# A change to a kernel

A Trainium2 kernel in raw Bass. Each change is traced through the code before it is run; then its result is given, and at the end why.

## The inputs

From the reference program:

~~~python
D_MODEL = 1024
BATCH = 1
SEQ = 512
DEPTH = 2
N_EVEN = (DEPTH + 1) // 2
N_ODD = DEPTH // 2
QBLK = 128
EPS = 1e-6
MASK_VALUE = -1e30
A_WIDTH = D_MODEL // 2
A_HEAD_DIM = 64
A_HEADS = A_WIDTH // (2 * A_HEAD_DIM)
B_WIDTH = D_MODEL - A_WIDTH
POOL_WINDOWS = (2, 4, 8, 16)
B_GROUPS = len(POOL_WINDOWS)
B_GROUP_DIM = B_WIDTH // B_GROUPS
AB_IN = 3 * A_WIDTH + B_WIDTH
C_HEAD_DIM = 64
C_Q_HEADS = D_MODEL // C_HEAD_DIM
C_KV_HEADS = 2
C_GROUP = C_Q_HEADS // C_KV_HEADS
C_WINDOW = 128
C_IN = (C_Q_HEADS + 2 * C_KV_HEADS) * C_HEAD_DIM
D_FF = 2816
CONV_W = 3
DEPTH_2 = 1
HEAD_DIM = 64
SSD_HEADS = 16
SSD_GROUPS = 2
SSD_STATE = 128
SSD_CONV = 4
SSD_CHUNK = 128
SSD_WIDTH = SSD_HEADS * HEAD_DIM
SSD_BC_WIDTH = SSD_GROUPS * SSD_STATE
SSD_XBC_WIDTH = SSD_WIDTH + 2 * SSD_BC_WIDTH
FOX_HEADS = 16
FOX_WIDTH = FOX_HEADS * HEAD_DIM
Q_BLOCK = 128
MIX_WIDTH = SSD_WIDTH + FOX_WIDTH
FFN_CONV = 3
NORM_EPS = 1e-6
Z_END = SSD_WIDTH
XBC_END = Z_END + SSD_XBC_WIDTH
def setup_inputs(seed=0):
    out = dict(first_inputs(seed))
    for name, value in second_inputs(seed + 1).items():
        if name != "x":
            out[name + "_2"] = value
    return out
def setup_inputs(seed=0):
    import zlib
    import numpy as np
    out = dict(_drawn_inputs(seed))
    spreads = {}
    factors = {'a_q_norm': 4.448,
     'a_k_norm': 5.637,
     'a_sub_norm': 4.216,
     'c_norm': 7.07,
     'c_q_norm': 8.0,
     'c_k_norm': 8.0,
     'f_norm': 2.944,
     'f_conv_b': 2.929,
     'norm_mix_w_2': 4.262,
     'ssd_conv_b_2': 21.406,
     'ssd_norm_w_2': 35.686,
     'fox_q_norm_w_2': 32.381,
     'fox_k_norm_w_2': 27.299,
     'norm_ffn_w_2': 17.483,
     'ffn_conv_b_2': 18.109,
     'c_sinks': 8.0,
     'ssd_d_2': 64.0}
    for name, (base, spread) in spreads.items():
        noise = np.random.default_rng([zlib.crc32(name.encode()), seed]).standard_normal(out[name].shape)
        drawn = base * np.exp(spread * noise) if base else spread * noise
        out[name] = jnp.asarray(drawn.astype(out[name].dtype))
    for name, factor in factors.items():
        out[name] = (out[name] * factor).astype(out[name].dtype)
    return out
~~~

## The kernel

This version passes the check below. Parts that the changes do not touch are left out, as marked.

~~~python
from contextlib import ExitStack
import concourse.bass as bass
from concourse import mybir
F32 = mybir.dt.float32
F32R = mybir.dt.float32r
BF16 = mybir.dt.bfloat16
ALU = mybir.AluOpType
ACT = mybir.ActivationFunctionType
P = 128
T = 512
D = 1024
DC = D // P
# ... lines 13 to 47 left out
PHASES = [
# ... lines 49 to 54 left out
    ("F2_U0", 12, 8, 2), ("F2_D0", 8, 12, 1), ("F2_U1", 10, 8, 2), ("F2_D1", 8, 10, 1),
# ... lines 56 to 106 left out
def slab_columns(a, i):
    s = a + 2 * i if isinstance(i, int) else a
# ... lines 109 to 119 left out
def blocks_program(nc, weights, xt, params, consts, scratch, out):
    with ExitStack() as ctx:
        def sem(name):
            return ctx.enter_context(nc.semaphore(name))
        place = [-(-nc.sbuf_base // 32) * 32]
        def at(name, cols, dt=F32, offset=None):
            off = place[0] if offset is None else offset
            t = nc.alloc_sbuf_tensor_at(name, [P, cols], dt, offset=off)
            if offset is None:
                place[0] += -(-cols * 4 // 32) * 32
            return t
        x = at("x", DC * T)
        xn_hi, xn_lo = at("xn_hi", DC * T, F32R), at("xn_lo", DC * T, F32R)
        mix_at = place[0]
        mix_hi, mix_lo = at("mix_hi", DC * T, F32R), at("mix_lo", DC * T, F32R)
# ... lines 135 to 161 left out
        psum = ctx.enter_context(nc.psum_tensor("banks", [P, 8, T], F32))
        def chunk(t, c, lo=0, hi=T):
            return t[:, bass.ds(c * T + lo, hi - lo)]
# ... lines 165 to 176 left out
        sq_q, sq_k, sq_o = chunk(tn, 0), chunk(tn, 1), chunk(tn, 2)
        sq_high, sq_rest = [chunk(more_r, 1), chunk(more_r, 2)], [chunk(tn_r, 0), chunk(tn_r, 1)]
        A_SPLIT, C_SPLIT, X_SPLIT = (4, 5), (3, 5, 6, 8), tuple(range(4, 16))
        sub_rs = chunk(more, 0)
        neg_max, row_sum, row_inv = small[:, 0:8], small[:, 8:16], small[:, 16:24]
        lam_s, lam_e, neg_lam, sub_g = small[:, 24:26], small[:, 26:28], small[:, 28:29], small[:, 29:30]
        qg = small[:, 30:33]
        neg_sink = small[:, 34:50]
        consts_in, masks_in = sem("consts_in"), sem("masks_in")
        gains_in, params_in, late_params_in = sem("gains_in"), sem("params_in"), sem("late_params_in")
        raw_first, hi_first, lo_first = [sem(f"raw_first{q}") for q in range(4)], sem("hi_first"), sem("lo_first")
        h_scaled = sem("h_scaled")
        x_in = [sem(f"x_in{q}") for q in range(5)]
        sq_second, hi_half = sem("sq_second"), sem("hi_half")
        raw_in = [sem("raw_in0"), sem("raw_in1")]
        hi_done, lo_done = sem("hi_done"), sem("lo_done")
        mm_done = sem("mm_done")
        banks_read = sem("banks_read")
        x_added, sq_done, sq_summed = sem("x_added"), sem("sq_done"), sem("sq_summed")
        stat_done, rs_ready = sem("stat_done"), sem("rs_ready")
        t_hi, xn_ready = sem("t_hi"), sem("xn_ready")
        conv_init, conv_done = sem("conv_init"), sem("conv_done")
        silu_done, prod_done, hid_hi_done, hid_lo_done = sem("silu_done"), sem("prod_done"), sem("hid_hi_done"), sem("hid_lo_done")
        act_self, dve_self = sem("act_self"), sem("dve_self")
        setup_done, lam_sum, lam_exp = sem("setup_done"), sem("lam_sum"), sem("lam_exp")
        pair_ready = sem("pair_ready")
        d_high, d_rest, c_high, c_rest = sem("d_high"), sem("d_rest"), sem("c_high"), sem("c_rest")
        f_high, f_rest = sem("f_high"), sem("f_rest")
        d_sq, d_stat, d_rs, d_qk = sem("d_sq"), sem("d_stat"), sem("d_rs"), sem("d_qk")
        d_turned_v, d_v = sem("d_turned_v"), sem("d_v")
        d_scored, d_max, d_exp, d_fin = sem("d_scored"), sem("d_max"), sem("d_exp"), sem("d_fin")
        d_pt, d_copied, d_pv, d_out = sem("d_pt"), sem("d_copied"), sem("d_pv"), sem("d_out")
        pooled_done, pool_mm, pool_high, pool_low = sem("pooled_done"), sem("pool_mm"), sem("pool_high"), sem("pool_low")
        sub_sq, sub_stat, sub_done, sub_scaled = sem("sub_sq"), sem("sub_stat"), sem("sub_done"), sem("sub_scaled")
        sub_high, sub_low, sub_last = sem("sub_high"), sem("sub_low"), sem("sub_last")
        cum_in = [sem("cum_in0"), sem("cum_in1")]
        x_scaled_in = sem("x_scaled_in")
        x_init, x_taps, x_silu, z_silu = sem("x_init"), sem("x_taps"), sem("x_silu"), sem("z_silu")
        dtf_ready, dtf_exp, cs_ready, cs_stored = sem("dtf_ready"), sem("dtf_exp"), sem("cs_ready"), sem("cs_stored")
        a_exp = sem("a_exp")
        turned, taken = sem("turned"), sem("taken")
        decays = sem("decays")
        cb_done, cb_taken = sem("cb_done"), sem("cb_taken")
        xd_ready, st_done, st_taken = sem("xd_ready"), sem("st_done"), sem("st_taken")
        acs_in = [sem("acs_in0"), sem("acs_in1")]
# ... lines 222 to 228 stand in the diff
        x_spilled = [sem("x_spilled0"), sem("x_spilled1")]
        f_in = [sem("f_in0"), sem("f_in1")]
        f_cum = [sem("f_cum0"), sem("f_cum1")]
        f_sq, f_stat, f_rs, f_qk = sem("f_sq"), sem("f_stat"), sem("f_rs"), sem("f_qk")
        f_turned_v, f_v = sem("f_turned_v"), sem("f_v")
        f_scored, f_max, f_exp, f_fin = sem("f_scored"), sem("f_max"), sem("f_exp"), sem("f_fin")
        f_pt, f_copied, f_pv, f_hi, f_out = sem("f_pt"), sem("f_copied"), sem("f_pv"), sem("f_hi"), sem("f_out")
        c_sq, c_stat, c_rs, c_qk = sem("c_sq"), sem("c_stat"), sem("c_rs"), sem("c_qk")
        c_turned_v, c_v = sem("c_turned_v"), sem("c_v")
        c_scored, c_max, c_exp, c_fin = sem("c_scored"), sem("c_max"), sem("c_exp"), sem("c_fin")
        c_pt, c_copied, c_pv, c_hi, c_out = sem("c_pt"), sem("c_copied"), sem("c_pv"), sem("c_hi"), sem("c_out")
        class Self:
            def __init__(self, eng, s):
                self.eng, self.s, self.n = eng, s, 0
            def mark(self, ins):
                ins.then_inc(self.s, 1)
                self.n = self.n + 1
            def wait(self):
                self.eng.wait_ge(self.s, self.n)
            def loop(self, n, body, per, head=0, tail=0):
                at = []
                def counted(i):
                    if not (isinstance(i, int) and i < head):
                        if not at:
                            at.append(self.n)
                        self.n = at[0] - head * per + i * per
                    body(i)
                    if isinstance(i, int) and head <= i < n - tail:
                        assert self.n == at[0] + (i + 1 - head) * per, (self.n, per)
                pairs(self.eng, n, counted, head, tail)
                if not tail:
                    self.n = at[0] + (n - head) * per
        run_sum, soft = chunk(att, 0), chunk(att, 1)
        raw_v, u_exp = chunk(att, 2), chunk(att, 3)
        ln_v, one_u, diff_u = chunk(att, 12), chunk(att, 13), chunk(att, 14)
        xdt = att[:, 4 * T:12 * T].rearrange("p (j f) -> p j f", j=4)
        b_tok = big[:, 20 * T:22 * T].rearrange("p (j f) -> p j f", j=4)
        cb = [chunk(big, 22), chunk(big, 23)]
        state = [chunk(att, 12 + j) for j in range(3)]
        xd = chunk(att, 15)
        acs = [chunk(att, 0), chunk(att, 1)]
        seg = [chunk(att, 2), chunk(att, 3), chunk(tn, 2), chunk(more, 0)]
        grow = [rs, rsk]
        c_grow = [chunk(tn, 0), chunk(tn, 1), chunk(more, 1), chunk(more, 2)]
# ... lines 273 to 367 left out
        def _(sp):
            for q, (k0, k1) in enumerate(FIRST_PIECES):
                cols = slice(k0 * T, k1 * T)
                sp.dma_start(x[:, cols], xt[:, cols]).then_inc(x_in[q], 16)
                part = slice(k0 * 2 * P, k1 * 2 * P)
                sp.dma_start(raw[:, part], weights[0:P, part]).then_inc(raw_first[q] if q < 4 else raw_in[0], 16)
            def late_loads():
                sp.dma_start(con[:, MASKS_AT:NCON], consts[:, MASKS_AT:NCON]).then_inc(masks_in, 16)
                sp.dma_start(par[:, LATE_AT:NPAR], params[:, LATE_AT:NPAR]).then_inc(late_params_in, 16)
            def slab(a, i, cols):
                if not (isinstance(i, int) and a + 2 * i < 2):
                    sp.wait_ge(lo_done, a + 2 * i - 1)
                sp.dma_start(raw[:, (a % 2) * SLAB:(a % 2) * SLAB + cols],
                             weights[bass.ds((a + 2 * i) * P, P), 0:cols]).then_inc(raw_in[a % 2], 16)
            def stream(name, lo=0, hi=None):
# ... lines 383 to 388 left out
                if n:
                    pairs(sp, n, body)
# ... lines 391 to 395 left out
            for step in order:
                if step == "A":
                    slab(1, 0, slab_columns(1, 0))
                    sp.dma_start(con[:, 0:MASKS_AT], consts[:, 0:MASKS_AT]).then_inc(consts_in, 16)
                    sp.dma_start(par[:, GAINS_AT:LATE_AT], params[:, GAINS_AT:LATE_AT]).then_inc(params_in, 16)
# ... lines 401 to 407 left out
                elif step == "S":
# ... lines 409 to 413 left out
                    def decay_row(h):
                        if h < 2:
                            sp.wait_ge(turned, 1)
                        else:
                            sp.wait_ge(seg_ready, 4 * (h - 1))
                            sp.wait_ge(grow_ready, h - 1)
                        sp.dma_start(acs[h % 2], scratch[h:h + 1, :].to_broadcast([P, T])).then_inc(acs_in[h % 2], 16)
                    def spill(s, m):
                        v = 2 * (s - xi) + m
                        sp.wait_ge(unit_read, unit_of(s, m) + 1)
                        sp.dma_start(spilled(v), stage[v % 2]).then_inc(x_spilled[v % 2], 16)
                    def fetch(it, whiches=(0, 1, 2)):
                        for w in whiches:
                            v = 6 * (it // 2) + 2 * w + it % 2
                            sp.wait_ge(x_spilled[v % 2], 16 * (v // 2 + 1))
                            sp.dma_start(f_qkv[it % 2][w], spilled(v)).then_inc(f_in[it % 2], 16)
                    def cums(it):
                        for m in range(2):
                            if it == 0 and m == 0:
                                sp.wait_ge(g_stat, 1)
                            elif it == 0:
                                sp.wait_ge(score_ready, SSD_HEADS)
                            elif it == 1 and m == 0:
                                sp.wait_ge(mix_second, 4)
                            elif it == 1:
                                sp.wait_ge(g_scaled, 4)
                            else:
                                sp.wait_ge(f_max, 8 * (it - 1))
                            sp.dma_start(f_bias[it % 2][m], scratch[32 + 2 * it + m:33 + 2 * it + m, :].to_broadcast([P, T])).then_inc(f_cum[it % 2], 16)
                    for s in (z, z + 1):
                        load(s)
                    sp.wait_ge(cs_ready, 1)
                    sp.dma_start(scratch[0:48, :], run_sum[0:48, :]).then_inc(cs_stored, 16)
                    load(z + 2)
                    sp.wait_ge(cs_stored, 16)
                    decay_row(0)
                    decay_row(1)
                    for t in range(S_STEPS):
                        h, part = head_step(t)
                        q, r = pair_step(t)
                        if S_PREP - 2 <= t < S_PREP:
                            decay_row(t - S_PREP + 4)
                        if r in (1, 2) and 2 * q + 3 + r < SSD_HEADS:
                            decay_row(2 * q + 3 + r)
                        if t >= 2:
                            for s in S_FILL[1][t - 2]:
                                load(s + 3)
                        if t >= 1:
                            for s, m in S_FILL[2][t - 1]:
                                if s >= xi:
                                    spill(s, m)
                        if (h, part) == (12, 1):
                            sp.wait_ge(cb_done, 2)
                            sp.wait_ge(st_done, 6)
                            fetch(0)
                        if (h, part) == (14, 1):
                            sp.wait_ge(c_ready, SSD_HEADS)
                            fetch(1, (0, 1))
                        if t == S_PREP + 2 * SSD_HEADS:
                            cums(0)
                    for s in S_FILL[1][S_STEPS - 2] + S_FILL[1][S_STEPS - 1]:
                        load(s + 3)
                    sp.wait_ge(g_scaled, 8)
                    fetch(1, (2,))
                    for s, m in S_FILL[2][S_STEPS - 1]:
                        spill(s, m)
                    cums(1)
                    for g in range(X_STEPS + 2):
                        it = g // 3
                        if g % 3 == 0 and it < X_PAIRS - 2:
                            sp.wait_ge(f_qk, 2 * it + 2)
                            sp.wait_ge(f_turned_v, it + 1)
                            fetch(it + 2)
                        if g % 3 == 0 and 1 <= it < X_PAIRS - 1:
                            cums(it + 1)
                        if g >= 2:
                            for s in X_FILL[1][g - 2]:
                                if s + 3 < xo + 4:
                                    load(s + 3)
# ... lines 493 to 503 stand in the diff
                for c in range(1, DC if base else DC // 2):
                    n = base // DC * (DC - 1) + c
                    pool.wait_ge(sq_done, base + c + 1)
                    if n > 1:
                        pool.wait_ge(sq_summed, n - 1)
                    pool.tensor_tensor(chunk(sq, 0), chunk(sq, 0), chunk(sq, c), ALU.add).then_inc(sq_summed, 1)
            sum_squares(0)
            for step in order:
                if step == "A":
                    for n in range(2 * A_HEADS):
                        it, which = n // 2, n % 2
                        if it < 2:
                            pool.wait_ge(banks_read, which + 1)
                        else:
                            pool.wait_ge(unit_read, 2 * which + it - 1)
                        if n >= 2:
                            pool.wait_ge(d_stat, n - 1)
                        q = chunk(big, 4 * which + it)
                        pool.tensor_tensor((sq_q, sq_k)[which], q, q, ALU.mult).then_inc(d_sq, 1)
                        if n in A_SPLIT:
                            pool.wait_ge(d_sq, n + 1)
                            pool.wait_ge(d_high, A_SPLIT.index(n) + 1)
                            pool.tensor_tensor(sq_rest[which], (sq_q, sq_k)[which], sq_high[which].bitcast(F32), ALU.subtract).then_inc(d_rest, 1)
                    for h in range(A_HEADS - 1):
                        pool.wait_ge(d_out, h + 1)
                        if h:
                            pool.wait_ge(sub_stat, h)
                        pool.tensor_tensor(sq_o, chunk(big, h), chunk(big, h), ALU.mult).then_inc(sub_sq, 1)
                        pool.wait_ge(sub_high, h + 1)
                        pool.tensor_tensor(a_sub_lo(h), chunk(big, h), a_sub_hi(h).bitcast(F32), ALU.subtract).then_inc(sub_low, 1)
                    sum_squares(8)
                elif step == "C":
                    for n in range(1 + C_PAIRS):
                        c = 8 if n == 0 else n - 1
                        pool.wait_ge(unit_read, UNITS_BEFORE[FIRST["C_Q0"]] + c + 1 if n else UNITS_BEFORE[FIRST["C_KV"]] + 1)
                        if n == 0:
                            pool.wait_ge(xn_ready, 24)
                        if n >= 2:
                            pool.wait_ge(c_stat, n - 1)
                        pool.tensor_tensor((sq_q, sq_k)[n % 2], chunk(big, c), chunk(big, c), ALU.mult).then_inc(c_sq, 1)
                    sum_squares(24)
                elif step == "S":
                    def group_sum(c):
                        n = c - 1 - c // 4
# ... lines 548 to 551 left out
                        pool.tensor_tensor(first, first, chunk(big, 12 + c), ALU.add).then_inc(g_sum, 1)
# ... lines 553 to 587 left out
        def _(pe):
            def slab(a, i, k_n, m_n, hi, lo, waits=None, between=None):
                p = a % 2
                s = a + 2 * i
                if not (isinstance(s, int) and s == 0):
                    pe.wait_ge(lo_done, s + 1)
                if not isinstance(s, int):
# ... lines 595 to 625 left out
            def linear(name, hi, lo, waits, stats=None):
                a, n, (k, m) = FIRST[name], NSLAB[name], KM[name]
                def body(i):
                    slab(a, i, k, m, hi, lo, waits if isinstance(i, int) and i == 0 else None)
                    first = stats is not None and isinstance(i, int) and i == 0
# ... lines 631 to 637 left out
            def down(name, hb):
# ... lines 639 to 645 left out
                def body(i):
                    if not (isinstance(i, int) and i == 0):
# ... lines 648 to 667 left out
            def stat(base):
                if base == 0:
                    pe.wait_ge(consts_in, 16)
                pe.wait_ge(sq_summed, (base // DC + 1) * (DC - 1))
# ... lines 672 to 1040 left out
            def c_stage():
                def first_slab(s):
# ... lines 1043 to 1048 left out
                    for k in range(DC):
# ... lines 1050 to 1056 left out
                        for m in range(2):
                            last = product(k, m, w_hi, xl, stop=(k == DC - 1))
                            if k == DC - 1:
# ... lines 1060 to 1161 left out
        def _(act):
            me = Self(act, act_self)
            made = set()
            def hi(a, i):
                s = a + 2 * i
                if isinstance(s, int) and (s >= last_slab or s in made):
# ... lines 1168 to 1170 left out
                if not isinstance(s, int):
# ... lines 1172 to 1174 left out
                sl = slice(p * SLAB, p * SLAB + slab_columns(a, i))
# ... lines 1176 to 1180 left out
            def add(name, x_base=None, gain=None):
# ... lines 1182 to 1184 left out
                def body(i):
                    if gain is not None:
                        for j in range(2):
# ... lines 1188 to 1190 left out
                            act.wait_ge(x_added, x_base + c + 1)
# ... lines 1192 to 1209 left out
            def ffn_up(name, conv, conv_b, c_base, n_base):
                a, n = FIRST[name], NSLAB[name]
                it_n = n // 2
                def body(i):
                    for j in range(2):
                        if j == 1 or (isinstance(i, int) and i == 0):
                            hi(a + j + 1, i)
                        if j == 0 and isinstance(i, int) and i == 0 and name[3:] == "U0":
                            token_norm()
                        for m in range(2):
                            c = c_base + 22 * j + 2 * i + m
                            act.wait_ge(h_scaled, 2 * n_base + 4 * i + 2 * j + m + 1)
                            if j == 0 and not (isinstance(i, int) and i == 0 and n_base == 0):
# ... lines 1223 to 1225 left out
                    if not (isinstance(i, int) and i == it_n - 1):
# ... lines 1227 to 1230 left out
                    if isinstance(i, int) and i == it_n - 1:
                        hi(a + 3, i)
                        made.add(a + 3 + 2 * i)
# ... lines 1234 to 1237 left out
            def ffn(f, x_base, gain):
# ... lines 1239 to 1242 left out
                add(f"{f}_D0")
                ffn_up(f"{f}_U1", conv, conv_b, cb + 12, nb + 12)
                add(f"{f}_D1", x_base + 8, gain)
# ... lines 1246 to 1349 left out
            def hi_piece(s, q, n, each=None):
                sl = slice(s % 2 * SLAB + slab_columns(s, 0) * q // n, s % 2 * SLAB + slab_columns(s, 0) * (q + 1) // n)
# ... lines 1352 to 1360 left out
            def c_stage():
# ... lines 1362 to 1421 left out
                for n in range(2):
                    if n:
                        hi(o + 4, 0)
                    for c in range(4 * n, 4 * n + 4):
                        act.wait_ge(unit_read, UNITS_BEFORE[o + 2] + c + 1)
                        next_input(c, ("f_norm", DC))
# ... lines 1428 to 1442 left out
            def ssd():
# ... lines 1444 to 1519 left out
                for c in range(4, DC):
# ... lines 1521 to 1588 left out
                        square_high(2 * ((g + 1) // 3 + 1) + (g + 1) % 3)
                high(X_PAIRS - 1)
                hi(xo + 3, 0)
                for n in range(2):
                    if n:
                        hi(xo + 4, 0)
                    for c in range(4 * n, 4 * n + 4):
                        act.wait_ge(unit_read, UNITS_BEFORE[xo + 2] + c + 1)
                        next_input(c, ("ffn_norm", 0))
            def gates():
                hi(FIRST["S_DTF"] + 1, 0)
                token_norm()
                hi(FIRST["S_DTF"] + 2, 0)
                act.wait_ge(dtf_ready, 1)
                me.mark(act.activation(u_exp[0:48, :], raw_v[0:48, :], ACT.Abs))
                me.wait()
                act.activation(u_exp[0:48, :], u_exp[0:48, :], ACT.Exp, scale=-1.0).then_inc(dtf_exp, 1)
                act.activation(a_col[0:48, :], pcol("a_log")[0:48, :], ACT.Exp).then_inc(a_exp, 1)
            act.dma_start(par[:, 0:GAINS_AT], params[:, 0:GAINS_AT]).then_inc(gains_in, 16)
            act.preload_act_table_set("natural_log_exp_and_others")
            act.wait_ge(gains_in, 16)
            for q, (k0, k1) in enumerate(FIRST_PIECES):
                act.wait_ge(x_in[q], 16)
                for c in range(k0, k1):
                    act.activation(chunk(xn_hi, c), chunk(x, c), ACT.Identity, scale=pcol("ab_norm", c)).then_inc(t_hi, 1)
                part = slice(k0 * 2 * P, k1 * 2 * P)
                act.wait_ge(raw_first[q] if q < 4 else raw_in[0], 16)
                act.activation(w_hi[:, part], raw[:, part], ACT.Identity).then_inc(hi_first if q < 4 else hi_done, 1)
            for c in range(DC):
                if c == 1:
                    hi_piece(1, 0, 2, hi_half)
                    hi_piece(1, 1, 2)
                act.activation(chunk(sq, c), chunk(x, c), ACT.Square).then_inc(sq_done, 1)
            act.wait_ge(consts_in, 16)
            for step in order:
                if step == "A":
                    act.wait_ge(params_in, 16)
                    a_stage()
                elif step == "C":
                    c_stage()
                elif step == "S":
                    gates()
                    xbc()
                    ssd()
                    x_stage()
# ... lines 1634 to 1639 stand in the diff
            split_ahead = set()
            def lo(a, i):
                s = a + 2 * i
                if isinstance(s, int) and (s >= last_slab or s in split_ahead):
                    return
                p = a % 2
                sl = slice(p * SLAB, p * SLAB + slab_columns(a, i))
                dve.wait_ge(hi_done, s + 1)
                dve.tensor_tensor(w_lo[:, sl], raw[:, sl], w_hi[:, sl].bitcast(F32), ALU.subtract).then_inc(lo_done, 1)
            def next_low(base, c, gain):
                name, g0 = gain
                dve.wait_ge(t_hi, base + c + 1)
                dve.scalar_tensor_tensor(out=chunk(xn_lo, c), in0=chunk(x, c), scalar=pcol(name, g0 + c), in1=chunk(xn_hi, c).bitcast(F32),
                                         op0=ALU.mult, op1=ALU.subtract).then_inc(xn_ready, 1)
            def add(name, base=None, gain=None):
                a, n, (k, m_n) = FIRST[name], NSLAB[name], KM[name]
                def body(i):
# ... lines 1657 to 1662 stand in the diff
                            last.then_inc(x_added, 1)
                        dve.wait_ge(x_added, x_count[0] + (2 * i + j + 1) * m_n)
                        dve.sem_inc(banks_read, 1)
                        if gain is not None:
                            for m in range(m_n):
                                c = (2 * i + j) * m_n + m
                                if c:
                                    next_low(base, c - 1, gain)
                pairs(dve, n // 2, body, head=n // 2 if gain is not None else 1, tail=0 if gain is not None else 1)
                if gain is not None:
                    next_low(base, DC - 1, gain)
                x_count[0] += n * m_n
            x_count = [0]
            def ffn_up(name, conv, c_base, n_base, n_rs=None):
                a, n = FIRST[name], NSLAB[name]
                def body(i):
                    for j in range(2):
                        if j == 1 or (isinstance(i, int) and i == 0):
                            lo(a + j + 1, i)
                        if n_rs is not None and j == 0 and isinstance(i, int) and i == 0:
                            dve.wait_ge(rs_ready, n_rs + 1)
                        dve.wait_ge(mm_done, PLAIN_BEFORE[a + j] + 2 * i + 1)
                        for m in range(2):
                            dve.tensor_tensor(chunk(scaled_h, 2 * j + m), psum[:, 2 * ((a + j) % 2) + m, :], token_rs[:, :], ALU.mult).then_inc(h_scaled, 1)
                        dve.wait_ge(h_scaled, 2 * n_base + 4 * i + 2 * j + 2)
                        dve.sem_inc(banks_read, 1)
                        for m in range(2):
                            c = c_base + 22 * j + 2 * i + m
                            t = 2 * j + m
                            bank = chunk(scaled_h, t)
                            dve.wait_ge(conv_init, 2 * n_base + 4 * i + t + 1)
                            me.mark(dve.scalar_tensor_tensor(
                                out=chunk(tmp, t, 1), in0=bank[:, 0:T - 1], scalar=pcol(conv, 3 * c + 1),
                                in1=chunk(tmp, t, 1), op0=ALU.mult, op1=ALU.add))
                            me.wait()
                            dve.scalar_tensor_tensor(
                                out=chunk(tmp, t, 2), in0=bank[:, 0:T - 2], scalar=pcol(conv, 3 * c),
                                in1=chunk(tmp, t, 2), op0=ALU.mult, op1=ALU.add).then_inc(conv_done, 1)
                    lo(a + 3, i)
                    if isinstance(i, int) and i == n // 2 - 1:
                        split_ahead.add(a + 3 + 2 * i)
                    dve.wait_ge(conv_done, 2 * n_base + 4 * i + 4)
                    for m in range(2):
                        dve.wait_ge(silu_done, n_base + 2 * i + m + 1)
# ... lines 1707 to 1712 left out
            def ffn(f, n_rs, base=None, gain=None):
# ... lines 1714 to 1716 left out
                add(f"{f}_D0")
                ffn_up(f"{f}_U1", conv, cb + 12, nb + 12)
                add(f"{f}_D1", base, gain)
            def a_stage():
# ... lines 1721 to 1725 left out
                def evacuate(s, m):
# ... lines 1727 to 1733 left out
                    dve.tensor_tensor(chunk(x, c), c_bank(u), chunk(x, c), ALU.add).then_inc(unit_read, 1)
                def lambdas():
                    dve.wait_ge(late_params_in, 16)
                    for j in range(2):
                        dve.tensor_tensor_reduce(
                            out=small[:, 96:160], in0=pcol("a_lambda", 128 * j, 64), in1=pcol("a_lambda", 128 * j + 64, 64),
                            scale=1.0, scalar=0.0, op0=ALU.mult, op1=ALU.add, accum_out=lam_s[:, j:j + 1]).then_inc(lam_sum, 1)
                        dve.wait_ge(lam_sum, j + 1)
                def neg_lambda():
# ... lines 1743 to 1745 left out
                    me.mark(dve.tensor_scalar(neg_lam, neg_lam, -(0.8 - 0.6), None, ALU.add))
# ... lines 1747 to 1755 left out
                def maxima(g):
# ... lines 1757 to 1761 left out
                    for m in range(2):
                        n = 2 * (g % 4) + m
                        dve.wait_ge(d_scored, 2 * g + m + 1)
                        dve.tensor_tensor_reduce(
                            out=a_prob(m, g)[:, 0:w], in0=psum[:, 4 + m, 0:w], in1=bias[it % 2][:, T - w:T], scale=-1.0,
                            scalar=3e38, op0=ALU.add, op1=ALU.min, accum_out=neg_max[:, n:n + 1]).then_inc(d_max, 1)
                def finish(g):
# ... lines 1769 to 1777 left out
                    dve.scalar_tensor_tensor(out=p0, in0=p0, scalar=row_inv[:, n:n + 1], in1=p1,
                                             op0=ALU.mult, op1=ALU.add).then_inc(d_fin, 1)
                def output(it):
                    dve.wait_ge(d_pv, 4 * it + 4)
                    dve.tensor_copy(chunk(big, it), psum[:, 0, :]).then_inc(d_out, 1)
# ... lines 1783 to 1793 left out
                for c in range(DC // 2 + 1, DC):
                    dve.wait_ge(sq_done, c + 1)
                    if c > DC // 2 + 1:
                        dve.wait_ge(sq_second, c - DC // 2 - 1)
                    dve.tensor_tensor(chunk(sq, DC // 2), chunk(sq, DC // 2), chunk(sq, c), ALU.add).then_inc(sq_second, 1)
                dve.wait_ge(sq_second, DC // 2 - 1)
                dve.wait_ge(sq_summed, DC // 2 - 1)
                dve.tensor_tensor(chunk(sq, 0), chunk(sq, 0), chunk(sq, DC // 2), ALU.add).then_inc(sq_summed, DC // 2)
# ... lines 1802 to 1819 left out
                for g in range(A_STEPS + 2):
# ... lines 1821 to 1825 left out
                    if g % 4 == 2 and it:
                        output(it - 1)
# ... lines 1828 to 1863 left out
                next_low(8, DC - 1, ("f_norm", 0))
            def lo_piece(s, q, n, half=None):
                sl = slice(s % 2 * SLAB + slab_columns(s, 0) * q // n, s % 2 * SLAB + slab_columns(s, 0) * (q + 1) // n)
# ... lines 1867 to 1873 left out
            def c_stage():
                def evacuate(s, m):
# ... lines 1876 to 1880 left out
                    else:
                        c = 4 * ((s - FIRST["C_O"]) % 2) + m
                        dve.wait_ge(unit_read, u)
                        dve.tensor_tensor(chunk(x, c), c_bank(u), chunk(x, c), ALU.add).then_inc(unit_read, 1)
# ... lines 1885 to 1899 left out
                def maxima(r):
# ... lines 1901 to 1904 left out
                        dve.wait_ge(c_pt, 2 * r - 2)
                    for m in range(2):
                        dve.wait_ge(c_scored, 2 * r + m + 1)
                        for b, i, w in c_blocks(r):
                            dve.tensor_tensor_reduce(
                                out=c_prob(m, r, b)[:, 256 - w:256], in0=psum[:, 4 + m, 256 * b + 256 - w:256 * b + 256],
                                in1=c_bias[it % 2][:, 256 * m + 256 - w:256 * m + 256], scale=-1.0,
                                scalar=neg_sink[:, 2 * it + m:2 * it + m + 1], op0=ALU.add, op1=ALU.min,
                                accum_out=neg_max[:, 2 * i + m:2 * i + m + 1]).then_inc(c_max, 1)
                def finish(r):
                    n = 4 * (r % 2)
                    dve.wait_ge(c_exp, 4 * r + 4)
                    me.mark(dve.reciprocal(row_inv[:, n:n + 4], row_sum[:, n:n + 4]))
                    me.wait()
                    for m in range(2):
                        for b, i, w in c_blocks(r):
                            pr = c_prob(m, r, b)[:, 256 - w:256]
                            last = dve.tensor_scalar(pr, pr, row_inv[:, 2 * i + m:2 * i + m + 1], None, ALU.mult)
                        last.then_inc(c_fin, 1)
                def square_rest(n):
                    dve.wait_ge(c_sq, n + 1)
                    dve.wait_ge(c_high, C_SPLIT.index(n) + 1)
                    dve.tensor_tensor(sq_rest[n % 2], (sq_q, sq_k)[n % 2], sq_high[n % 2].bitcast(F32), ALU.subtract).then_inc(c_rest, 1)
                def output(it):
                    dve.wait_ge(c_hi, it + 1)
                    dve.tensor_tensor(c_lo_chunk(it), psum[:, 2, :], c_hi_chunk(it).bitcast(F32), ALU.subtract).then_inc(c_out, 1)
                q, o = FIRST["C_Q"], FIRST["C_O"]
                lo(FIRST["C_Q0"], 0)
                dve.wait_ge(rs_ready, 3)
                evacuate(FIRST["C_KV"], 0)
                evacuate(FIRST["C_KV"], 1)
                lo(q, 0)
                evacuate(FIRST["C_Q0"], 0)
                scaled(0)
                lo(q + 1, 0)
                scaled(1)
                alibi(0, 0)
                alibi(0, 1)
                evacuate(q, 0)
                sink_columns(0)
                evacuate(q, 1)
                for r in range(C_ROUNDS + 2):
                    if 1 <= r <= C_ROUNDS:
                        finish(r - 1)
                    if r % 2 == 0 and 0 < r < C_ROUNDS:
# ... lines 1950 to 1960 stand in the diff
                    for s, m, done in C_UNIT_STEPS:
                        if done == r - 1 and done >= 0:
                            evacuate(s, m)
                    for s, g0, n in C_FILL:
                        if n < 4 and r == g0 + 1:
                            lo_piece(s + 1, 0, 1)
                        elif n >= 4 and g0 + 1 <= r < g0 + 3:
                            lo_piece(s + 1, r - g0 - 1, 2)
                for s, m, done in C_UNIT_STEPS:
                    if done == C_ROUNDS + 1:
                        evacuate(s, m)
                output(C_PAIRS - 1)
                lo(o + 3, 0)
                for n in range(2):
                    if n:
                        lo(o + 4, 0)
                    for m in range(4):
                        evacuate(o + 2 + n, m)
                        if 4 * n + m:
                            next_low(24, 4 * n + m - 1, ("f_norm", DC))
                next_low(24, DC - 1, ("f_norm", DC))
            def xbc():
                a = FIRST["S_XBC"]
                for n in range(NSLAB["S_XBC"]):
                    dve.wait_ge(mm_done, PLAIN_BEFORE[a + n + 1])
                    for m in range(2):
                        dve.tensor_tensor(chunk(att, 4 + 2 * (n % 2) + m), psum[:, 2 * ((a + n) % 2) + m, :], token_rs[:, :], ALU.mult).then_inc(x_scaled_in, 1)
                    dve.wait_ge(x_scaled_in, 2 * n + 2)
                    dve.sem_inc(banks_read, 1)
                    for m in range(2):
                        c, t = 2 * n + m, 2 * (n % 2) + m
                        bank = chunk(att, 4 + t)
                        dve.wait_ge(x_init, c + 1)
                        for back in (1, 2, 3):
                            ins = dve.scalar_tensor_tensor(
                                out=chunk(tmp, t, back), in0=bank[:, 0:T - back], scalar=pcol("ssd_conv", 4 * c + 3 - back),
                                in1=chunk(tmp, t, back), op0=ALU.mult, op1=ALU.add)
                            if back < 3:
                                me.mark(ins)
                                me.wait()
                            else:
                                ins.then_inc(x_taps, 1)
                        if m == 0:
                            lo(a + n + 2, 0)
                            if n == NSLAB["S_XBC"] - 1:
# ... lines 2006 to 2024 left out
            def gates():
# ... lines 2026 to 2028 left out
                r = slice(0, 48)
# ... lines 2030 to 2034 left out
                dve.tensor_scalar(raw_v[r, :], raw_v[r, :], pcol("dtf_bias")[r, :], ccol("sign")[r, :], ALU.add, ALU.mult).then_inc(dtf_ready, 1)
                lo(a + 2, 0)
            r = slice(0, 48)
            s_u, s_sq, poly = one_u[r, :], diff_u[r, :], ln_v[r, :]
            def softplus_ratio():
                dve.wait_ge(dtf_exp, 1)
                in_turn(dve.tensor_scalar(poly, u_exp[r, :], 2.0, None, ALU.add))
# ... lines 2042 to 2046 left out
            def softplus_terms(orders):
                for n in orders:
                    in_turn(dve.scalar_tensor_tensor(out=poly, in0=poly, scalar=1.0 / n, in1=s_sq, op0=ALU.add, op1=ALU.mult))
            def softplus_sum():
                in_turn(dve.scalar_tensor_tensor(out=poly, in0=poly, scalar=1.0, in1=s_u, op0=ALU.add, op1=ALU.mult))
                in_turn(dve.tensor_scalar(raw_v[r, :], raw_v[r, :], 0.0, None, ALU.max))
                in_turn(dve.scalar_tensor_tensor(out=soft[r, :], in0=poly, scalar=2.0, in1=raw_v[r, :], op0=ALU.mult, op1=ALU.add))
            def running_sums():
# ... lines 2055 to 2057 left out
                dve.tensor_tensor_scan(run_sum[r, :], ccol("scan_keep", 0, T)[r, :], diff_u[r, :], 0.0, ALU.mult, ALU.add).then_inc(cs_ready, 1)
            def ssd():
# ... lines 2060 to 2091 left out
                def segment(h):
# ... lines 2093 to 2095 left out
                    for j in range(4):
                        s_ = slice(j * P, (j + 1) * P)
                        dve.tensor_scalar(seg[h % 4][:, s_], acs[h % 2][:, s_], cs_t[:, j, h:h + 1], 0.0, ALU.subtract, ALU.min).then_inc(seg_ready, 1)
                def taken_y(c):
                    dve.wait_ge(y_done, 2 * c + 2)
                    dve.scalar_tensor_tensor(out=chunk(big, c), in0=chunk(big, c), scalar=pcol("ssd_d", c), in1=psum[:, 5 + c % 2, :],
                                             op0=ALU.mult, op1=ALU.add).then_inc(y_taken, 1)
# ... lines 2103 to 2118 left out
                def next_state(g, j):
# ... lines 2120 to 2127 left out
                    dve.tensor_tensor(state[j], state[j], psum[:, st_bank(g, j), :], ALU.add).then_inc(st_taken, 1)
# ... lines 2129 to 2197 left out
                for c in range(4, DC):
# ... lines 2199 to 2207 left out
            def x_stage():
# ... lines 2209 to 2212 left out
                def evacuate(s, m):
# ... lines 2214 to 2217 left out
                    dve.tensor_tensor(chunk(x, c), c_bank(u), chunk(x, c), ALU.add).then_inc(unit_read, 1)
                def maxima(r):
# ... lines 2220 to 2226 left out
                    for m in range(2):
                        dve.wait_ge(f_scored, 2 * r + m + 1)
                        for i, col, w in f_blocks(r):
                            dve.tensor_tensor_reduce(
                                out=f_prob(m, r)[:, col:col + w], in0=psum[:, 4 + m, col:col + w], in1=f_bias[it % 2][m][:, 0:w], scale=-1.0,
                                scalar=3e38, op0=ALU.add, op1=ALU.min, accum_out=neg_max[:, 2 * i + m:2 * i + m + 1]).then_inc(f_max, 1)
# ... lines 2233 to 2247 left out
                def output(it):
                    dve.wait_ge(f_hi, it + 1)
                    dve.tensor_tensor(f_out_lo(it), psum[:, 0, :], f_out_hi(it).bitcast(F32), ALU.subtract).then_inc(f_out, 1)
# ... lines 2251 to 2258 left out
                for g in range(X_STEPS + 2):
# ... lines 2260 to 2266 left out
                    if g == 0:
                        for c in range(4, DC):
                            gated_low(c)
                    if g % 3 == 2 and it >= 1:
                        output(it - 1)
# ... lines 2272 to 2282 left out
                output(X_PAIRS - 1)
# ... lines 2284 to 2291 left out
                next_low(40, DC - 1, ("ffn_norm", 0))
            def pool_group(g):
# ... lines 2294 to 2296 left out
                me.mark(dve.tensor_tensor_scan(run, ccol("one").to_broadcast([P, T]), u, 0.0, ALU.mult, ALU.add))
# ... lines 2298 to 2318 left out
            for q, (k0, k1) in enumerate(FIRST_PIECES):
                part = slice(k0 * 2 * P, k1 * 2 * P)
# ... lines 2321 to 2340 left out
def _chunks(np, w, cols, m):
    k = w.shape[0] // P
    return w[:, cols].reshape(k, P, len(cols)).transpose(1, 0, 2).reshape(P, k * len(cols))
def _weights(np, a):
    slabs = []
    def put(w, cols):
        s = _chunks(np, w, np.asarray(cols), None)
# ... lines 2348 to 2357 left out
    def ffn(up, down):
        c = 0
        for half in HALF:
# ... lines 2361 to 2363 left out
            for n in range(DC):
# ... lines 2365 to 2393 left out
def _params(np, a):
    def cols(v):
# ... lines 2396 to 2408 left out
    parts = {
        "ab_norm": cols(a["ab_norm"]), "c_norm": cols(a["c_norm"]), "f_norm": cols(a["f_norm"]),
        "mix_norm": cols(a["norm_mix_w_2"]), "ffn_norm": cols(a["norm_ffn_w_2"]),
        "f_conv": np.concatenate([taps(a["f_conv"][0]), taps(a["f_conv"][1])], axis=1),
        "f_conv_b": cols(a["f_conv_b"]), "ffn_conv": taps(a["ffn_conv_w_2"][0]), "ffn_conv_b": cols(a["ffn_conv_b_2"]),
        "ssd_conv": taps(a["ssd_conv_w_2"][0]), "ssd_conv_b": cols(a["ssd_conv_b_2"]),
        "ssd_norm": cols(a["ssd_norm_w_2"]), "ssd_d": cols(np.repeat(a["ssd_d_2"].reshape(-1), 64)),
        "a_q": twice(a["a_q_norm"]), "a_k": twice(a["a_k_norm"]), "c_q": twice(a["c_q_norm"]), "c_k": twice(a["c_k_norm"]),
        "x_q": twice(a["fox_q_norm_w_2"]), "x_k": twice(a["fox_k_norm_w_2"]),
        "a_sub": a["a_sub_norm"].reshape(P, 1), "b_scale": cols(a["b_scale"]), "sinks": wide(a["c_sinks"].reshape(-1)[np.array(C_HEADS)]),
# ... lines 2419 to 2446 left out
def kernel(**inputs):
# ... lines 2448 to 2452 left out
    arrays = {
        "weights": _weights(np, a),
        "xt": np.ascontiguousarray(x.reshape(T, DC, P).transpose(2, 1, 0).reshape(P, DC * T)),
# ... lines 2456 to 2461 left out
    out = nc.dram_tensor("out", (P, DC * T), F32, kind="ExternalOutput").ap()
# ... lines 2463 to 2465 left out
    return y.reshape(P, DC, T).transpose(2, 1, 0).reshape(1, T, D)
~~~

## The check

Each version is built for the chip and then run in the instruction-level simulator with its race detector on. The run must end, and the outputs must be finite and agree with the reference within bounds. A version can fail by a data race, a semaphore race, a deadlock, NaN or inf, wrong values, a read of memory that it has not written, or a refusal by the build. The simulator fills memory that was never written with NaN and refuses most reads of bytes that still belong to an earlier tile.

## Change 1, to the kernel above

~~~diff
--- before.py
+++ after.py
@@ -222,7 +222,7 @@
         grow_ready, seg_ready, decay_ready, score_ready, c_ready = sem("grow_ready"), sem("seg_ready"), sem("decay_ready"), sem("score_ready"), sem("c_ready")
         y_done, y_taken, gated = sem("y_done"), sem("y_taken"), sem("gated")
         g_sq, g_sum, g_stat = sem("g_sq"), sem("g_sum"), sem("g_stat")
-        stored = sem("stored")
+        stored, half_stored = sem("stored"), sem("half_stored")
         unit_done, unit_read = sem("unit_done"), sem("unit_read")
         g_rs, g_scaled, g_hi = sem("g_rs"), sem("g_scaled"), sem("g_hi")
         mix_first, mix_second = sem("mix_first"), sem("mix_second")
@@ -493,11 +493,15 @@
                 else:
                     ffn(step)
             last = 48
-            for q in range(4):
+            for q in range(3):
                 sp.wait_ge(x_added, last - DC + 2 * q + 2)
                 cols = slice(2 * q * T, 2 * (q + 1) * T)
                 sp.dma_start(out[:, cols], x[:, cols]).then_inc(stored, 16)
-            sp.wait_ge(stored, 4 * 16)
+            for n in range(2):
+                sp.wait_ge(x_added, last - 1 + n)
+                cols = slice(6 * T + n * T, 7 * T + n * T // 2)
+                sp.dma_start(out[:, cols], x[:, cols]).then_inc(stored, 16)
+            sp.wait_ge(stored, 5 * 16)
         @block.gpsimd
         def _(pool):
             def sum_squares(base):
@@ -1634,6 +1638,9 @@
                 else:
                     xb, gain = {"F0": (0, ("c_norm", 0)), "F1": (16, ("mix_norm", 0)), "F2": (32, None)}[step]
                     ffn(step, xb, gain)
+            act.wait_ge(x_added, 49)
+            act.dma_start(out[:, 15 * T // 2:8 * T], x[:, 15 * T // 2:8 * T]).then_inc(half_stored, 16)
+            act.wait_ge(half_stored, 16)
         @block.vector
         def _(dve):
             me = Self(dve, dve_self)
@@ -1657,6 +1664,11 @@
                     for j in range(2):
                         lo(a + j + 1, i)
                         dve.wait_ge(mm_done, PLAIN_BEFORE[a + j] + 2 * i + 1)
+                        if name == "F2_D1" and isinstance(i, int) and i == n // 2 - 1 and j == 1:
+                            for lo_, hi_ in ((0, T // 2), (T // 2, T)):
+                                dve.tensor_tensor(chunk(x, DC - 1, lo_, hi_), psum[:, 2 * ((a + j) % 2), lo_:hi_], chunk(x, DC - 1, lo_, hi_),
+                                                  ALU.add).then_inc(x_added, 1)
+                            return
                         for m in range(m_n):
                             c = (2 * i + j) * m_n + m
                             last = dve.tensor_tensor(chunk(x, c), psum[:, 2 * ((a + j) % 2) + m, :], chunk(x, c), ALU.add)
@@ -1950,11 +1962,13 @@
                         sink_columns(r // 2)
                     if r % 2 == 1 and (r + 1) // 2 + 2 in C_SPLIT:
                         square_rest((r + 1) // 2 + 2)
+                    if r == 10:
+                        output(r // 2 - 2)
                     if r < C_ROUNDS:
                         maxima(r)
                     if r % 2 == 1 and r // 2 + 1 < C_PAIRS:
                         scaled(1 + r // 2 + 1)
-                    if r % 2 == 0 and r >= 4:
+                    if r % 2 == 0 and r >= 4 and r != 10:
                         output(r // 2 - 2)
                     if r // 2 + 1 < C_PAIRS:
                         alibi(r // 2 + 1, r % 2)
~~~

### Trace

1. Hunks in order.
 - A new semaphore `half_stored` is created.
 - The SP tail has three two-chunk stores, then two smaller stores, and waits for `5 * 16`.
 - ACT gains a final wait on `x_added` 49, a DMA of the last half chunk, and a wait on `half_stored`.
 - DVE's `add` splits the last chunk of `F2_D1` into two adds, increments `x_added` twice and returns early.
 - In the C stage, `output(3)` moves ahead of `maxima(10)`. It touches PSUM bank 2, `c_lo_chunk(3)`, `c_hi` and `c_out`.

2. Semaphore budget. The printed `sem(...)` calls, lists expanded, come to about 152, and `half_stored` makes 153. The Trainium skill's overview page gives 256 hardware semaphores per NeuronCore. The count stays below the 256 on the core, of which some are reserved.

3. The count of `x_added`. `F2_D1` is `8, 10, 1`, so it has n = 8 slabs and m_n = 1, and c = 2i + j. F0, F1 and F2 each add 8 + 8 chunks, 48 in all. Before `F2_D1`, `x_count[0]` is 40. Trip i=0: j=0 brings 41, j=1 brings 42. Trip i=2: 45 and 46. Trip i=3, j=0: chunk 6 brings 47, followed by the wait for 40 + 7 = 47. Trip i=3, j=1: the new branch brings 48 and 49.

4. Is the branch reached with an integer i? For `gain` None, `pairs` is called with `head=1, tail=1`. The body of `pairs` is left out, but elsewhere `isinstance(i, int) and i == n // 2 - 1` relies on the unrolled tail, and `Self.loop` shows the tail to be integer trips (`head <= i < n - tail`). So i=3 arrives as an integer. The name is `f"{f}_D1"` with f = "F2", which matches.

5. The two adds. For `(0, 256)`, `chunk(x, 7, 0, 256)` is columns 3584 to 3840. For `(256, 512)` it is 3840 to 4096. The PSUM operand is bank `2 * ((a + j) % 2)`, which equals the old address with m = 0, columns 0:256 and 256:512. Each instruction has one PSUM input, one SBUF input and an SBUF output, all fp32, which is legal on VectorE. `lo(a + j + 1, i)` and the wait on `mm_done` still precede the branch. The two halves are disjoint, so no wait is needed between them.

6. What does `return` skip? It skips the wait for `x_added` and `dve.sem_inc(banks_read, 1)`. `banks_read` frees a PE bank for a later slab. This is the last slab of the last phase; F2 has `gain` None, and nothing printed on PE follows it. After the body only `x_count[0] += n * m_n` runs, which is Python bookkeeping with no later user. The skipped increment strands nobody.

7. SP stores. q=0 waits for 48 - 8 + 2 = 42, columns 0:1024. q=1 waits for 44, q=2 for 46, ending at 3072. n=0 waits for 47, columns 6T to 7T: 3072:3584, chunk 6. n=1 waits for 48, columns 7T to 7T + 256: 3584:3840. Could 48 be met before the first half lands? The second half's increment comes from the same engine, whose queue the PSUM page calls strict FIFO, and the increment is attached to the add itself. The count 48 therefore means chunk 7's first half. The second half writes other bytes while the DMA reads.

8. `stored` receives 5 increments of 16, total 80, and the wait is `5 * 16`. Since the wait asks for the full total, the DMA page's warning about partial counts from two transfers does not bite. Every transfer has landed.

9. ACT's store. It waits for 49, which is the complete count, so both halves are written. Columns `15 * T // 2` = 3840 to 4096 abut SP's 3840 with no gap or overlap. `half_stored` is fresh, used by one DMA, and waited at 16. ACT may start DMAs, as its early `act.dma_start` of `par` shows. ACT's other `x_added` waits are in `add` with a gain, below 48. All 4096 columns are covered once.

10. C stage at r=10. Old DVE order: `finish(9)`, `maxima(10)`, `output(3)`. New: `finish(9)`, optional square work, `output(3)`, `maxima(10)`. At r=8 the order is still `maxima(8)` then `output(2)`, and at r=12 `maxima(12)` then `output(4)`. The exclusion `r != 10` keeps `output(3)` from running twice, so `c_out` still steps 3, 4, 5 in order.

11. Can this close a cycle? `output(3)` waits for `c_hi` 4, which ACT gives after pair 3's product, rounds 6 and 7. `finish(7)` ran at DVE r=8, and its inputs to the transposes are two trips old by r=10. A cycle would need ACT to run its exponentials of round 10, which need `c_max` from `maxima(10)`, before the high half of pair 3, or PE to hold pair 3's product behind something of that kind. PE's scores of round 10 do not need `maxima(10)`. The ACT and PE loops of the C stage are left out, so the exact place of `c_hi` 4 cannot be read. The printed lines show no dependency of round 7's product on round 10's maxima.

12. Does the move open a race? `output(3)` reads bank 2 and `c_hi_chunk(3)`, both ordered by its own `c_hi` wait. It writes `c_lo_chunk(3)`, whose mapping is left out. It loses the cover of `maxima(10)`'s waits on `c_scored` 21 and 22 and `c_pt` 18. For an older reader such as pair 3's own scores, `c_hi` 4 already implies the pair's PE work. `maxima(10)` uses banks 4 and 5 and probability buffers, apart from bank 2, and does not read the low chunk.

13. Weighing. The store rearrangement closes exactly in counts and columns. The riskiest new access is `output(3)` ahead of `maxima(10)`; the line `dve.wait_ge(c_hi, it + 1)` orders its data, while a deadlock rests on unseen ACT order. The forecast is a pass, with a hang as the main alternative.

Verdict before the run: it passes the check (chance of passing: 80 in 100).

### Result

The version passed the check. It also gave the right result on a Trainium2 chip.

## Why change 1 passed

A near version failed with a semaphore race:

~~~text
SemaphoreRace: SP (I-14631) waits for semaphore $208 stored >= 64, which can be met by SP (I-786) (incremented it to 16), SP (I-788) (incremented it to 32), SP (I-790) (incremented it to 48), SP (I-792) (incremented it to 64) and also by SP (I-790) (incremented it to 48), SP (I-792) (incremented it to 64), SP (I-794) (incremented it to 80), Activation (I-10882) (incremented it to 96): on hardware the wait may pass after either.
~~~

From that version to this one:

~~~diff
--- before.py
+++ after.py
@@ -223,5 +223,5 @@
         y_done, y_taken, gated = sem("y_done"), sem("y_taken"), sem("gated")
         g_sq, g_sum, g_stat = sem("g_sq"), sem("g_sum"), sem("g_stat")
-        stored = sem("stored")
+        stored, half_stored = sem("stored"), sem("half_stored")
         unit_done, unit_read = sem("unit_done"), sem("unit_read")
         g_rs, g_scaled, g_hi = sem("g_rs"), sem("g_scaled"), sem("g_hi")
@@ -502,5 +502,5 @@
                 cols = slice(6 * T + n * T, 7 * T + n * T // 2)
                 sp.dma_start(out[:, cols], x[:, cols]).then_inc(stored, 16)
-            sp.wait_ge(stored, 4 * 16)
+            sp.wait_ge(stored, 5 * 16)
         @block.gpsimd
         def _(pool):
@@ -1640,6 +1640,6 @@
                     ffn(step, xb, gain)
             act.wait_ge(x_added, 49)
-            act.dma_start(out[:, 15 * T // 2:8 * T], x[:, 15 * T // 2:8 * T]).then_inc(stored, 16)
-            act.wait_ge(stored, 6 * 16)
+            act.dma_start(out[:, 15 * T // 2:8 * T], x[:, 15 * T // 2:8 * T]).then_inc(half_stored, 16)
+            act.wait_ge(half_stored, 16)
         @block.vector
         def _(dve):
~~~

The easiest place to break was the tail: six stores instead of four, issued from two queues. SP issues three two-chunk stores, then columns 3072:3584 and 3584:3840, all on `stored`. The total is 80 and `sp.wait_ge(stored, 5 * 16)` asks for all of it. ACT issues 3840:4096 on `half_stored` and waits for its only increment, 16. Each wait can therefore be met in one way only.

The near version put ACT's store on `stored` too, so six stores made 96, while SP kept `4 * 16`. Its message says the wait for 64 can be met by SP's first four stores, or by a mix that includes I-794 and Activation's I-10882. The rule comes from that message. The DMA page gives the ground: the completions of DMAs in flight together are not ordered, and a count short of their total does not say which bytes landed. The lines that differ are the new semaphore, `5 * 16`, and ACT's increment and wait.

The data is ordered as well. The split add takes `x_added` from 47 to 48 and 49, SP's last store waits for 48 and ACT's for 49, and VectorE is strict FIFO. The early `return` skips only a wait and a `banks_read` increment after the last slab. The moved `output(3)` keeps `dve.wait_ge(c_hi, it + 1)`.

The trace in hindsight. The forecast was right. Steps 7 to 9 decided it: they matched each wait to the full total of its semaphore (80 and 16) and covered all 4096 columns once. The near version's message confirms that this was the exposed place.

One detail of step 10 is false: no square work can stand between `finish(9)` and `output(3)`, since `square_rest` is called only where `r % 2 == 1`; at r=10 the printed call there is `sink_columns(5)`. The conclusion of that step does not depend on it. Step 2's 152 semaphores, step 3's 47, 48 and 49, and step 12's 21, 22 and 18 all recount.

Step 4 inferred the integer tail from `Self.loop`, since `pairs` is left out. Step 6 rested on unseen PE lines. Steps 11 and 12 could not read where ACT gives `c_hi` 4 or where `c_lo_chunk(3)` lies. The pass settles these doubts for the simulator. The chip run gave the right result, which shows no hang in that run.

To carry over. When a change splits final stores or moves one to another engine's queue, recount every increment of the completion semaphore: each wait should need the full total of the DMAs that share it, apart from those ordered after the wait or after the increments it counts, or the moved store needs its own semaphore.
